# A change to a kernel

A Trainium2 kernel in raw Bass for eight cores. Each change is traced through the code before it is run; then its result is given, and at the end why.

## The inputs

From the reference program:

~~~python
D_MODEL = 1024
BATCH = 4
SEQ = 4096
DEPTH = 1
ATTN_HEADS = 4
ATTN_HEAD_DIM = 64
ATTN_WIDTH = ATTN_HEADS * 2 * ATTN_HEAD_DIM
CONV_WIDTH = D_MODEL // 2
CONV_K = 3
Q_BLOCK = 128
NORM_EPS = 1e-6
LAMBDA_PARAM_STD = 0.1
IN_SPLITS = (
    ATTN_WIDTH,
    ATTN_WIDTH,
    ATTN_WIDTH,
    ATTN_WIDTH,
    CONV_WIDTH,
    CONV_WIDTH,
    CONV_WIDTH,
    CONV_WIDTH,
    D_MODEL,
    D_MODEL,
)
IN_COLS = sum(IN_SPLITS)
kernel_name = "hybrid_diffattn_shortconv_gated_merge"
def setup_inputs(seed: int = 0) -> dict:
    key = jax.random.key(seed)
    ks = jax.random.split(key, 16)
    f32 = jnp.float32
    nrm = lambda k, shape, s: jax.random.normal(k, shape, f32) * s
    return {
        "x": nrm(ks[0], (BATCH, SEQ, D_MODEL), 1.0),
        "w_in": nrm(ks[1], (DEPTH, D_MODEL, IN_COLS), D_MODEL ** -0.5),
        "lambda_q1": nrm(ks[2], (DEPTH, ATTN_HEAD_DIM), LAMBDA_PARAM_STD),
        "lambda_k1": nrm(ks[3], (DEPTH, ATTN_HEAD_DIM), LAMBDA_PARAM_STD),
        "lambda_q2": nrm(ks[4], (DEPTH, ATTN_HEAD_DIM), LAMBDA_PARAM_STD),
        "lambda_k2": nrm(ks[5], (DEPTH, ATTN_HEAD_DIM), LAMBDA_PARAM_STD),
        "subln_gain": 1.0 + nrm(ks[6], (DEPTH, 2 * ATTN_HEAD_DIM), 0.02),
        "conv_w": nrm(ks[7], (DEPTH, CONV_K, CONV_WIDTH), CONV_K ** -0.5),
        "w_attn_o": nrm(ks[8], (DEPTH, ATTN_WIDTH, D_MODEL), ATTN_WIDTH ** -0.5),
        "w_conv_o": nrm(ks[9], (DEPTH, CONV_WIDTH, D_MODEL), CONV_WIDTH ** -0.5),
        "b_merge": nrm(ks[10], (DEPTH, 2 * D_MODEL), 0.01),
        "w_out": nrm(ks[11], (DEPTH, D_MODEL, D_MODEL), D_MODEL ** -0.5),
        "g_pre": 1.0 + nrm(ks[12], (DEPTH, D_MODEL), 0.02),
        "g_post": 1.0 + nrm(ks[13], (DEPTH, D_MODEL), 0.02),
    }
~~~

## The kernel

This version passes the check below. Parts that the changes do not touch are left out, as marked.

~~~python
import contextlib
import math
import ml_dtypes
import numpy as np
import concourse.bass as bass
import concourse.mybir as mybir
from concourse.bass_utils import run_bass_kernel_spmd
F32 = mybir.dt.float32
BF16 = mybir.dt.bfloat16
AF = mybir.ActivationFunctionType
ALU = mybir.AluOpType
D = 1024
KC = 8
NT = 4096
NOWN = 2048
NB = 16
EPS = 1e-6
LAM_INIT = 0.8 - 0.6 * math.exp(-0.3 * 0)
SLOPES = [2.0 ** (-8.0 * (i + 1) / 4) for i in range(4)]
# ... lines 20 to 34 stand in the diff
BACKLOG = 3.5
AHEAD_MAX = 0.5
CONV_LAG = 1
TAP_RANK = 5
# ... lines 39 to 50 stand in the diff
    def diag(dl, place=None):
        return [(4 * s + dl, [(qb, qb if place is None else place) for qb in range(dl, 4)], True)]
# ... lines 53 to 59 left out
GROUPS = [(s, h) for one, two in ((3, 0), (2, 1)) for h in range(4) for s in (one, two)]
S_ORDER = [3, 0, 2, 1]
UNITS = []
# ... lines 63 to 66 left out
NG = len(GROUPS)
PIECES = [(n, kds) for n in range(NU) for kds in PIECE_KDS]
# ... lines 69 to 71 left out
    return sum(len(cols) for _, cols, _ in UNITS[n][3])
def exp_calls(p):
    n, kds = PIECES[p]
    _, s, h, segs, _, _ = UNITS[n]
# ... lines 76 to 91 stand in the diff
    for j, cols, dg in segs:
        for k, (qb, cb) in enumerate(cols):
# ... lines 94 to 100 left out
def width(k):
    return 32 if k == NSTAT - 1 else 128 * len(STAT[k])
def deal_blocks():
    order = {"pe": [], "act": [], "dve": [], "pool": []}
    clock = {"pe": 0.0, "act": 0.0, "dve": 0.0, "pool": 0.0}
    lag = {"pe": 0.3, "act": 0.25, "dve": 0.25, "pool": 0.3}
# ... lines 107 to 122 stand in the diff
        end[item] = clock[eng] + lag[eng]
    def when(*items):
        t = 0.0
        for it in items:
            if it not in end:
                return None
# ... lines 129 to 136 stand in the diff
        def offer(rank, item, cost, *need):
            t = when(*need)
# ... lines 139 to 152 stand in the diff
                    t = when(block_in(n))
                    if t is not None:
# ... lines 155 to 210 stand in the diff
            assert now < 1000.0
            continue
        t, rank, item, cost = min(ready, key=lambda c: c[1])
        did(eng, item, cost)
        kind = item[0]
        if kind == "part":
            step[item[1]] += 1
            if item[2] == 3:
                value = item[1] + 1
        elif kind == "value":
            value += 1
        elif kind == "tile":
            tiles.append(item[1])
        else:
# ... lines 225 to 232 stand in the diff
    for h in range(1, 4):
        out += [("k", 1, 3, h)] + [("k", 0, t, h) for t in range(4)] + [("q", 0, t, h) for t in S_ORDER]
# ... lines 235 to 243 left out
def deal():
    order = {"pe": [], "act": [], "dve": [], "pool": []}
    clock = {"pe": 0.0, "act": 0.0, "dve": 0.0, "pool": 0.0}
    lag = {"pe": 0.22, "act": 0.13, "dve": 0.13, "pool": 0.15}
    end = {}
    def did(eng, item, cost):
        order[eng].append(item)
        clock[eng] += cost
        end[item] = clock[eng] + lag[eng]
# ... lines 253 to 267 left out
    nx = {"qk": 0, "av": 0, "exp": 0, "z": 0, "tr": 0, "mask": 0, "comb": 0, "w": 0, "conv": 0}
# ... lines 269 to 313 left out
    while True:
# ... lines 315 to 317 left out
        eng = min(clock, key=lambda k: (clock[k], k))
        now = clock[eng]
        cands = []
# ... lines 321 to 439 left out
        if eng == "act":
# ... lines 441 to 462 left out
            if not ready:
                times = [c[0] for c in cands]
                clock["act"] = max(now + 0.02, min(times + [now + 0.3]))
                continue
            ready.sort(key=lambda c: c[1])
# ... lines 468 to 474 stand in the diff
            elif item[0] == "copy_a":
                raws.pop(0)
                did("act", item, 0.45)
# ... lines 478 to 481 left out
        if eng == "dve":
            for item in vec:
                kind = item[0]
                rank = 5
# ... lines 486 to 595 left out
        for item in pool_q:
# ... lines 597 to 612 left out
        item, cost = ready[0][1:]
# ... lines 614 to 622 left out
        self.engine = engine
        self.seen = {}
    def wait_ge(self, sem, value):
        if self.seen.get(id(sem), 0) < value:
            self.seen[id(sem)] = value
            self.engine.wait_ge(sem, value)
def build_program():
    nc = bass.Bass("TRN2", target_bir_lowering=False)
    def din(name, shape, dt=F32):
        return nc.dram_tensor(name, list(shape), dt, kind="ExternalInput").ap()
    x_perm = din("x_perm", [NT, D])
# ... lines 634 to 656 left out
    for item in order["pe"]:
        if item[0] in ("av", "avm"):
# ... lines 659 to 669 left out
    with contextlib.ExitStack() as st:
        K = 1024
        ARENA_BYTES = 212736
        arena = st.enter_context(nc.sbuf_tensor("arena", [128, ARENA_BYTES // 2], BF16))
        psum = st.enter_context(nc.psum_tensor("psum", [128, 8, 512], F32))
        def reg(off, nbytes, dt):
            assert off + nbytes <= ARENA_BYTES, (off, nbytes)
            a = arena[:, off // 2:(off + nbytes) // 2]
            return a.bitcast(F32) if dt == F32 else a
        def bank(b):
            return psum[:, b, :]
# ... lines 681 to 683 left out
        def take(n):
            nonlocal o
            r = o
            o += (n + 63) // 64 * 64
            return r
        identb = reg(take(256), 256, BF16)
        mask = reg(take(1024), 1024, BF16).rearrange("p (a q) -> p a q", a=4)
        fsc = reg(take(64), 32, F32)
# ... lines 692 to 694 left out
        small = reg(take(512), 512, F32)
        cw = reg(take(48), 48, F32)
        bm = reg(take(64), 64, F32)
        stats = reg(take(1024), 1024, F32)
# ... lines 699 to 705 stand in the diff
        assert g_off + 4160 <= 9 * K + 512
        assert o <= 9 * K + 512, o
        o = 9 * K + 512
        hTo = reg(take(32 * K), 32 * K, BF16).rearrange("p (a b) -> p a b", a=KC)
        hTh = reg(take(512), 512, BF16).rearrange("p (a b) -> p a b", a=KC)
        v_off = take(33280)
        V = reg(v_off, 33280, BF16).rearrange("p (j h e) -> p j h e", j=32, h=4)
        kt_off = take(32 * K)
        KT = [reg(kt_off + h * 8 * K, 8 * K, BF16) for h in range(4)]
# ... lines 715 to 717 left out
        pt_off = take(12 * K)
# ... lines 719 to 724 left out
        PT = [reg(a, 4 * K, BF16).rearrange("p (a q) -> p a q", a=4) for a in (pt_off, pt_off + 4 * K, pt_off + 8 * K, spare_off)[:NPT]]
        late_ring = [take(2 * K), take(2 * K)]
        r0 = o
        take(20 * K)
        hTp = [reg(take(8 * K), 8 * K, BF16).rearrange("p (a b) -> p a b", a=KC) for _ in range(2)]
# ... lines 730 to 742 stand in the diff
        o = r0
        ring = [reg(a, 2 * K, BF16).rearrange("p (a b) -> p a b", a=KC) for a in [take(2 * K) for _ in range(4)] + late_ring]
# ... lines 745 to 761 left out
        ostage = [reg(a, 4 * K, F32) for a in (wz_off, wz_off + 4 * K, sz_off, spare_off)]
# ... lines 763 to 768 stand in the diff
        S_E2 = small[:, 7:8]
        S_NLAM = small[:, 8:9]
        S_NEGH = small[:, 12:16]
        S_R = [small[:, 16 + 8 * i:24 + 8 * i] for i in range(2)]
        S_L = [small[:, 32 + 8 * i:40 + 8 * i] for i in range(2)]
        S_LL = [small[:, 48 + 8 * i:56 + 8 * i] for i in range(2)]
# ... lines 775 to 786 stand in the diff
        d_wk = [sem(f"wk_landed{h}") for h in range(4)]
# ... lines 788 to 793 left out
        d_xres = [sem(f"xres_landed{b}") for b in range(NOS)]
# ... lines 795 to 807 stand in the diff
        s_normed = sem("columns_normed")
        s_vmm = sem("values_summed")
        s_v = sem("values_stored")
        s_kqmm = sem("keys_summed")
        s_kq = sem("keys_stored")
# ... lines 813 to 854 left out
        def x_source(n):
            kd, i = BLOCKS[n]
# ... lines 857 to 869 stand in the diff
            if what == "k":
                c0 = (kd * 4 + t) * 512
                return KT[h][:, c0:c0 + 512]
            return QT[h][:, t * 512:(t + 1) * 512]
# ... lines 874 to 881 left out
        def partner_keys_used(t):
            return max(k for k, x in enumerate(KQ_EARLY) if x[0] == "k" and x[1:3] == (1, t)) + 1
        def sync_program(engine):
# ... lines 885 to 903 stand in the diff
            engine.dma_start(out=cw, in_=cw_d).then_inc(d_const, 16)
            engine.dma_start(out=bm, in_=bm_d).then_inc(d_const, 16)
            engine.dma_start(out=gainb, in_=gsub.partition_broadcast(128)).then_inc(d_const, 16)
# ... lines 907 to 912 stand in the diff
                if n < NB:
                    if n >= NOS:
                        sp.wait_ge(s_oadd, n - NOS + 1)
                    engine.dma_start(out=xres[n % NOS], in_=x_perm[OUT[n] * 128:(OUT[n] + 1) * 128, :]).then_inc(d_xres[n % NOS], 16)
            sp.wait_ge(s_cgate, 16)
            sp.wait_ge(s_out, NSIDE)
            for n in range(NOS):
                residual(n)
            for n in range(NB - 1):
                sp.wait_ge(s_oadd, n + 1)
                engine.dma_start(out=out_own[OUT[n] * 128:(OUT[n] + 1) * 128, :], in_=ostage[n % NOS]).then_inc(d_out[n % NOS], 16)
                residual(n + NOS)
            sp.wait_ge(s_tail, 4)
            i = OUT[NB - 1]
            engine.dma_start(out=out_own[i * 128:(i + 1) * 128, 0:512], in_=ostage[(NB - 1) % NOS][:, 0:512]).then_inc(d_last[0], 16)
            for b in range(NOS):
                sp.wait_ge(d_out[b], 16 * len(range(b, NB - 1, NOS)))
            sp.wait_ge(d_last[0], 16)
# ... lines 931 to 956 stand in the diff
                kd, i = BLOCKS[n]
# ... lines 958 to 960 left out
                for kc in steps:
                    pe.wait_ge(d_wv[kc // 2], 16)
                    h = hTo[:, kc, i * 128:(i + 1) * 128] if kd == 0 else hTp[(i // 4) % 2][:, kc, (i % 4) * 128:(i % 4 + 1) * 128]
                    mm = engine.matmul(bank(value_bank(n)), lhsT=h, rhs=wv[kc // 2][:, kc % 2, :], start=(kc == 0), stop=(kc == KC - 1))
                if kc == KC - 1:
                    mm.then_inc(s_vmm, 1)
            def kq_step(what, kd, t, h, bk, kc):
                if (what, h) in KQ_RING and (what, kd, t, h) in KQ_LATE:
                    w = ring[KQ_RING[what, h]]
                else:
                    w = wk[h] if what == "k" else wq[h]
                rhs = hTo[:, kc, t * 512:(t + 1) * 512] if kd == 0 else hTp[t % 2][:, kc, :]
# ... lines 973 to 995 stand in the diff
                block_ready(n)
            pe.wait_ge(s_v, 2 * NB)
            pe.wait_ge(s_kq, len(KQ_EARLY))
            def scores(p):
                n, kds = PIECES[p]
                _, s, h, segs, _, _ = UNITS[n]
                for what, kd, t, hh in KQ_LATE:
                    if hh == h and (what == "k" or t == s):
                        pe.wait_ge(s_out, side_at["kq", what, kd, t, hh] + 1)
# ... lines 1005 to 1134 left out
            for n in range(NB):
# ... lines 1136 to 1143 left out
                for half in range(2):
                    for j in range(KC):
                        mm = engine.matmul(bank(b0 + half), lhsT=yT[:, j, i * 128:(i + 1) * 128], rhs=wo[:, j, half * 512:(half + 1) * 512],
                                           start=(j == 0), stop=(j == KC - 1))
                    mm.then_inc(s_omm, 1)
# ... lines 1149 to 1186 stand in the diff
            def exponentials(p):
                n = PIECES[p][0]
# ... lines 1189 to 1197 stand in the diff
                slot = tanh_slot(x)
# ... lines 1199 to 1206 left out
                engine.activation(out=tt[slot], in_=bank(SIDE_BANK[i]), func=AF.Tanh, scale=0.5).then_inc(s_tanh, 1)
# ... lines 1208 to 1230 left out
            for n in range(NB - 1):
                b0 = 2 * (n % 4)
                act.wait_ge(s_omm, 2 * n + 2)
                engine.activation(out=junkf.rearrange("p (a n) -> p a n", a=2), in_=psum[:, b0:b0 + 2, :], func=AF.Square,
                                  accum_out=ssf[:, n:n + 1]).then_inc(s_osq, 1)
# ... lines 1236 to 1239 left out
            for half in range(2):
                act.wait_ge(s_omm, 2 * n + half + 1)
                engine.activation(out=junkf[:, half * 512:half * 512 + 512], in_=bank(b0 + half), func=AF.Square,
                                  accum_out=ssf[:, n + half:n + half + 1]).then_inc(s_osq, 1)
            act.wait_ge(s_tail, 3)
            out_root(n)
            act.wait_ge(s_tail, 5)
            i = OUT[n]
# ... lines 1248 to 1294 stand in the diff
                    store_values(item[1])
                if item == ("store", NBLK - 5):
                    ve.wait_ge(d_const, 112)
                    engine.scalar_tensor_tensor(out=lam_t[:, 0:64], in0=lamt[:, 0:64], scalar=1.0, in1=lamt[:, 64:128],
                                                op0=ALU.mult, op1=ALU.mult, accum_out=S_S1).then_inc(s_lamsum, 1)
                    engine.scalar_tensor_tensor(out=lam_t[:, 64:128], in0=lamt[:, 128:192], scalar=1.0, in1=lamt[:, 192:256],
                                                op0=ALU.mult, op1=ALU.mult, accum_out=S_S2).then_inc(s_lamsum, 1)
                    engine.tensor_scalar(out=gainb, in0=gainb, scalar1=float(0.5 * (1.0 - LAM_INIT)), scalar2=None,
                                         op0=ALU.mult).then_inc(s_scaled, 1)
# ... lines 1304 to 1497 left out
            for half in range(2):
                cols = slice(half * 512, half * 512 + 512)
                engine.scalar_tensor_tensor(out=ostage[b][:, cols], in0=ostage[b][:, cols], scalar=rsf[:, n:n + 1], in1=xres[b][:, cols],
                                            op0=ALU.mult, op1=ALU.add).then_inc(s_tail, 1)
        def gpsimd_program(engine):
            po = Once(engine)
# ... lines 1504 to 1547 stand in the diff
                src = w_y[src[1]] if isinstance(src, tuple) else w_chunk[src]
# ... lines 1549 to 1551 left out
            po.wait_ge(s_vmm, 2 * NB)
# ... lines 1553 to 1657 left out
        hi = bf(f)
        lo = bf(f - hi.astype(np.float32))
        per_r.append((mask, f.reshape(128, 8), np.ascontiguousarray(np.stack([hi, lo], axis=3).reshape(128, 16))))
# ... lines 1661 to 1664 left out
        x_perm = np.ascontiguousarray(np.concatenate([xb[r::2], xb[1 - r::2]], axis=0).reshape(NT, D))
# ... lines 1666 to 1672 left out
        in_maps.append(dict(x_perm=x_perm, x_turn=x_turn, x_halo=x_halo, mask=per_r[r][0], fsc=per_r[r][1], fone=per_r[r][2],
                            **shared))
# ... lines 1675 to 1681 left out
~~~

## The check

Each version is built for the chip and then run in the instruction-level simulator with its race detector on. The run must end, and the outputs must be finite and agree with the reference within bounds. A version can fail by a data race, a semaphore race, a deadlock, NaN or inf, wrong values, a read of memory that it has not written, or a refusal by the build. The simulator fills memory that was never written with NaN and refuses most reads of bytes that still belong to an earlier tile.

## Change 1, to the kernel above

~~~diff
--- before.py
+++ after.py
@@ -20,15 +20,15 @@
 NPT = 4
 NZ = 2
 NR = 6
-NX = 10
+NX = 8
+NTOK = 2
 NOS = 4
 FIRST = 4
-FULL = 4
-SINGLE = 12
+SINGLE = 8
 EARLY_TILES = 30
-X_AT = (4.4, 7.0, 10.0, 14.0, 18.0, 21.0, 24.5, 28.0, 31.5, 35.0)
-WEIGHT_AT = {"v": (9.0, 11.5, 14.0, 16.5), "k": (20.0, 23.0, 26.5, 30.0), "q": (33.5, 37.0)}
-RECIPROCAL = 0.0045
+X_AT = (4.6, 9.0, 12.0, 14.5, 19.5, 23.0, 26.5, 30.0)
+TOKENS_AT = (38.0, 40.0)
+WEIGHT_AT = {"v": (9.0, 13.5, 16.0, 18.0), "k": (21.5, 25.0, 28.5, 32.0), "q": (34.0, 38.0)}
 PIECE_KDS = ((0,), (1,))
 Z_AHEAD = 0
 PACE = 0.05
@@ -39,12 +39,26 @@
 JOIN_LEAD = 0.35
 BLOCKS = []
 for t_ in range(4):
-    BLOCKS += [(0, 4 * t_ + d_) for d_ in range(4)] + [(1, 4 * t_ + d_) for d_ in range(4)]
+    BLOCKS += [(1, 4 * t_ + d_) for d_ in range(4)] + [(0, 4 * t_ + d_) for d_ in range(4)]
 BLOCKS.append((2, 0))
 NBLK = len(BLOCKS)
-STAT = [[n] for n in range(SINGLE)] + [[n, n + 1] for n in range(SINGLE, NBLK - 1, 2)] + [[NBLK - 1]]
+OWN = [n for n in range(NBLK) if BLOCKS[n][0] != 1]
+PARTNER = [n for n in range(NBLK) if BLOCKS[n][0] == 1]
+BY_TOKENS = PARTNER[FIRST:]
+HALVED = [n for n in range(NBLK) if n not in BY_TOKENS]
+STAT = [[n] for n in HALVED if n < SINGLE]
+for n_ in HALVED[len(STAT):-1:2]:
+    STAT.append([n_, n_ + 1])
+STAT.append([NBLK - 1])
 STAT_OF = {n: k for k, blocks in enumerate(STAT) for n in blocks}
 NSTAT = len(STAT)
+RAW = [[n] for n in PARTNER[:FIRST]] + [PARTNER[k:k + 2] for k in range(FIRST, len(PARTNER), 2)]
+RAW_OF = {n: k for k, blocks in enumerate(RAW) for n in blocks}
+NORM_COUNT, normed_ = {}, 0
+for k_ in range(FIRST, NSTAT):
+    normed_ += KC
+    for n_ in STAT[k_]:
+        NORM_COUNT[n_] = normed_
 def group_units(s):
     def full(j):
         return [(j, [(qb, qb) for qb in range(4)], False)]
@@ -76,16 +90,14 @@
     at = {}
     for j, cols, _ in segs:
         for qb, cb in cols:
-            at[cb] = float(SLOPES[h] * 256.0 * (j - (4 * s + qb if h == 0 else 4 * s + 1.5)))
+            at[cb] = (float(SLOPES[h] * 256.0 * (j - (4 * s + qb if h == 0 else 4 * s + 1.5))), j if kds == (1,) else None)
     runs = []
     for cb in sorted(at):
         if runs and runs[-1][1] == cb and runs[-1][2] == at[cb]:
             runs[-1][1] = cb + 1
         else:
             runs.append([cb, cb + 1, at[cb]])
-    if len(runs) == 1:
-        return [(2 * kd, 2 * kd + 2, *runs[0]) for kd in kds]
-    return [(2 * kds[0], 2 * kds[-1] + 2, *r_) for r_ in runs]
+    return [(2 * kds[0], 2 * kds[-1] + 2, c0, c1, *b) for c0, c1, b in runs]
 def av_list(n, kds, masked):
     _, s, h, segs, first, _ = UNITS[n]
     order = []
@@ -107,16 +119,18 @@
     end = {}
     for n in range(NX):
         end["x", n] = X_AT[n]
-    nx = {"square": 0, "hi": FULL, "root": 0, "lo": FULL, "norm": 0, "store": 0, "sum": 0, "tree": FULL, "copy": 0}
+    for r in range(NTOK):
+        end["tokens", BY_TOKENS[r]] = TOKENS_AT[r]
+    nx = {"square": 0, "raw": 0, "token": 0, "troot": 0, "root": 0, "norm": FIRST, "scale": 0, "store": 0, "spread": 0, "tree": 0, "copy": 0}
     step = {n: 0 for n in range(FIRST)}
-    must = [("k", 0, 0, 0)]
+    must = []
     for t in range(4):
-        must += [("k", 0, t, 0)] * (t > 0) + [("q", 0, t, 0)] + [("k", 1, t, h) for h in range(4) if t < 3 or h == 0]
+        must += [("k", 1, t, h) for h in range(4) if t < 3 or h == 0] + [("k", 0, t, 0), ("q", 0, t, 0)]
     more = [x for t in range(4) for x in [("k", 0, t, h) for h in range(1, 4)] + [("q", 0, t, 1)]]
     tiles = []
     value = 0
     def chunk(x):
-        return 2 * x[2] + x[1]
+        return 2 * x[2] + 1 - x[1]
     def did(eng, item, cost):
         order[eng].append(item)
         clock[eng] = round(clock[eng] + cost, 6)
@@ -129,8 +143,15 @@
             t = max(t, end[it])
         return t
     def block_in(n):
-        return ("norm", STAT_OF[n])
-    while nx["norm"] < NSTAT or value < NBLK - 1 or len(tiles) < EARLY_TILES or nx["copy"] < len(tiles) or nx["store"] < NBLK - 1:
+        return ("raw", RAW_OF[n]) if n in RAW_OF else ("norm", STAT_OF[n])
+    free, loaded = {}, [NX]
+    def next_x(n):
+        free[n + NX] = clock[eng] + lag[eng] + 3.5
+        while loaded[0] < NBLK and loaded[0] in free:
+            end["x", loaded[0]] = max(end["x", loaded[0] - 1] + 2.0, free[loaded[0]])
+            loaded[0] += 1
+    while (nx["norm"] < NSTAT or value < NBLK - 1 or len(tiles) < EARLY_TILES or nx["copy"] < len(tiles) or nx["store"] < NBLK - 1
+           or nx["raw"] < len(RAW)):
         eng = min(clock, key=lambda k: (clock[k], k))
         now = clock[eng]
         cands = []
@@ -139,14 +160,11 @@
             if t is not None:
                 cands.append((t, rank, item, cost))
         if eng == "pe":
-            mm = 0.2158 * (2 if now < 13.0 else 1)
-            k = nx["sum"]
+            mm = 0.2158 * (2 if now < 16.0 else 1)
+            k = nx["spread"]
             if k < NSTAT:
-                need = [("root", k - 2)] if k >= 2 else []
-                if k < FULL:
-                    offer(0, ("sum", k), 8 * mm, ("square", k), *need)
-                else:
-                    offer(0, ("sum", k), width(k) / 1200.0 + 0.1, ("lo", k), *need)
+                need = [("root" if k - 2 < FIRST else "norm", k - 2)] if k >= 2 else []
+                offer(0, ("spread", k), 0.6 if k < FIRST else width(k) / 600.0 + 0.1, *[("tree", n) for n in STAT[k]], *need)
             for n in range(FIRST):
                 q = step[n]
                 if q < 4 and all(step[m] > q or (m > n and step[m] >= 0) for m in range(n)):
@@ -155,56 +173,67 @@
                         cands.append((max(t, WEIGHT_AT["v"][q]), 1 + n, ("part", n, q), 2 * mm))
             n = value
             if FIRST <= n < NBLK - 1:
-                offer(10 * STAT_OF[n // 4 * 4] + 8, ("value", n), 8 * mm + 0.05, block_in(n), ("store", n - 2))
+                offer(40 * (n // 4) + 8, ("value", n), 8 * mm + 0.05, block_in(n), ("store", n - 2))
             if value >= FIRST and len(tiles) < EARLY_TILES:
                 for rank, x in [(0, x) for x in must if x not in tiles] + [(1000, x) for x in more if x not in tiles]:
                     c = chunk(x)
                     need = [block_in(n) for n in range(4 * c, 4 * c + 4)]
                     if len(tiles) >= 4:
                         need.append(("copy", len(tiles) - 4))
-                    else:
+                    elif len(tiles) >= 2:
                         need.append(("store", FIRST - 1))
                     left = EARLY_TILES - len(tiles) - sum(1 for y in must if y not in tiles)
                     t = when(*need)
                     if t is not None and (rank == 0 or left > 0):
-                        cands.append((max(t, WEIGHT_AT[x[0]][x[3]]), rank + 10 * STAT_OF[4 * c] + 9, ("tile", x), 8 * mm + 0.05))
+                        cands.append((max(t, WEIGHT_AT[x[0]][x[3]]), rank + 40 * c + 9, ("tile", x), 8 * mm + 0.05))
         elif eng == "act":
-            n = nx["square"]
-            if n < NBLK:
-                need = [("x", n)]
-                if n >= 2:
-                    need.append(("sum", n - 2) if n - 2 < FULL else ("tree", n - 2))
-                offer(2, ("square", n), 1.01 if n < NBLK - 1 else 0.4, *need)
-            k = nx["hi"]
-            if k < NSTAT:
-                offer(1, ("hi", k), 0.11 + width(k) / 1200.0, ("tree", STAT[k][-1]), ("sum", k - 2))
             k = nx["root"]
             if k < NSTAT:
-                offer(0, ("root", k), 0.11 + width(k) / 1200.0, ("sum", k), *([("norm", k - 2)] if k >= 2 else []))
+                offer(0, ("root", k), 0.3 if k < FIRST else 0.21 + width(k) / 1200.0, ("spread", k), *([("norm", k - 2)] if k >= FIRST + 2 else []))
             k = nx["copy"]
             if k < len(tiles):
-                offer(1.5, ("copy", k), 0.54, ("tile", tiles[k]))
+                offer(1, ("copy", k), 0.55, ("tile", tiles[k]))
+            k = nx["raw"]
+            if k < len(RAW):
+                need = [("x", n) for n in RAW[k]]
+                i = BLOCKS[RAW[k][0]][1]
+                if i >= 8:
+                    t2 = i // 4 - 2
+                    need += [("value", n) if n >= FIRST else ("part", n, 3) for n in range(8 * t2, 8 * t2 + 4)]
+                    need += [("tile", x) for x in must if x[0:3] == ("k", 1, t2)]
+                offer(3 + 10 * RAW[k][0], ("raw", k), KC * (0.15 + 128 * len(RAW[k]) / 1200.0), *need)
+            n = nx["square"]
+            if n < len(HALVED):
+                need = [("x", HALVED[n])]
+                if n >= 2:
+                    need.append(("tree", HALVED[n - 2]))
+                offer(2 + 10 * HALVED[n] - 40 * (n >= FIRST), ("square", HALVED[n]), 1.06 if HALVED[n] < NBLK - 1 else 0.4, *need)
+            n = nx["troot"]
+            if n < len(BY_TOKENS):
+                offer(0.5, ("troot", BY_TOKENS[n]), 0.3, ("token", BY_TOKENS[n]))
+            n = nx["token"]
+            if n < len(BY_TOKENS):
+                offer(4 + 10 * BY_TOKENS[n], ("token", BY_TOKENS[n]), 1.06, ("tokens", BY_TOKENS[n]))
         elif eng == "dve":
-            k = nx["lo"]
-            if k < NSTAT:
-                offer(0, ("lo", k), 0.13 + width(k) / 960.0, ("hi", k), ("sum", k - 2))
+            n = nx["scale"]
+            if n < len(PARTNER):
+                m = PARTNER[n]
+                offer(0, ("scale", m), 0.45, ("root", STAT_OF[m]) if m in STAT_OF else ("troot", m))
             n = nx["store"]
             if n < NBLK - 1:
-                offer(1, ("store", n), 0.72, ("part", n, 3) if n < FIRST else ("value", n))
+                need = [("scale", n)] if n in RAW_OF else []
+                offer(1, ("store", n), 0.72, ("part", n, 3) if n < FIRST else ("value", n), *need)
             k = nx["norm"]
             if k < NSTAT:
-                need = [("root", k)]
-                kd, i = BLOCKS[STAT[k][0]]
-                if kd == 1 and i >= 8:
-                    t2 = i // 4 - 2
-                    need += [("value", n) if n >= FIRST else ("part", n, 3) for n in range(8 * t2 + 4, 8 * t2 + 8)]
-                    need += [("tile", x) for x in must if x[0:3] == ("k", 1, t2)]
-                offer(2, ("norm", k), 0.2 + width(k) * RECIPROCAL + KC * (0.062 + width(k) / 960.0), *need)
+                offer(2, ("norm", k), 0.2 + width(k) * 0.0073 + KC * (0.13 + width(k) / 960.0), ("root", k))
         else:
             n = nx["tree"]
-            if n < NBLK:
-                k = STAT_OF[n]
-                offer(0, ("tree", n), 2.6 if n < NBLK - 1 else 1.0, ("square", n), *([("lo", k - 4)] if k >= FULL + 4 else []))
+            if n < len(HALVED):
+                need = [("square", HALVED[n])]
+                k = STAT_OF[HALVED[n]]
+                if k >= 4:
+                    need.append(("spread", k - 4))
+                offer(0, ("tree", HALVED[n]), 2.7 if HALVED[n] < NBLK - 1 else 1.0, *need)
         ready = [c for c in cands if c[0] <= now]
         if not ready:
             clock[eng] = round(max(now + 0.02, min([c[0] for c in cands] + [now + 0.3])), 6)
@@ -225,8 +254,14 @@
             nx[kind] += 1
         if kind == "norm":
             for n in STAT[item[1]]:
-                if n + NX < NBLK:
-                    end["x", n + NX] = max(end["x", n + NX - 1] + 1.9, end[item] + 3.5)
+                next_x(n)
+        elif kind == "raw":
+            for n in RAW[item[1]]:
+                next_x(n)
+        elif kind == "token":
+            r = nx["token"] - 1 + NTOK
+            if r < len(BY_TOKENS):
+                end["tokens", BY_TOKENS[r]] = max(end["tokens", BY_TOKENS[r - 1]] + 2.0, end[item] + 3.5)
     return order, tiles
 def late_tiles(early):
     out = []
@@ -468,7 +503,7 @@
             item = ready[0][2]
             if item[0] == "exp":
                 nx["exp"] += 1
-                did("act", item, sum(0.117 + (a1 - a0) * (c1 - c0) * 128 / 1200.0 for a0, a1, c0, c1, _ in exp_calls(item[1])))
+                did("act", item, sum(0.117 + (a1 - a0) * (c1 - c0) * 128 / 1200.0 for a0, a1, c0, c1, _, _ in exp_calls(item[1])))
                 n = PIECES[item[1]][0]
                 if n in MASKED and item[1] == PIECES_OF[n][-1]:
                     vec.append(("mask", n))
@@ -699,7 +734,7 @@
         hpair = reg(take(128), 128, F32).rearrange("p (b n) -> p b n", b=NB)
         hcc = reg(take(128), 128, F32)
         gcol = reg(take(64), 32, F32)
-        onesb = reg(take(256), 256, BF16)
+        take(256)
         g_off = take(4 * K)
         gpost = reg(g_off, 4 * K, F32)
         raw = reg(g_off, 4160, F32).rearrange("p (m q e) -> p m q e", m=2, q=4)
@@ -730,13 +765,12 @@
         wk = [reg(take(2 * K), 2 * K, BF16).rearrange("p (a b) -> p a b", a=KC) for _ in range(4)]
         wq = [reg(take(2 * K), 2 * K, BF16).rearrange("p (a b) -> p a b", a=KC) for _ in range(2)]
         wv = [reg(take(2 * K), 2 * K, BF16).rearrange("p (a b) -> p a b", a=2) for _ in range(4)]
-        xr = reg(pt_off, 40 * K, F32).rearrange("p (n a b) -> p n a b", n=NX, a=KC)
+        xr = reg(pt_off, 32 * K, F32).rearrange("p (n a b) -> p n a b", n=NX, a=KC)
+        xtok = [reg(pt_off + (32 + 4 * i) * K, 4 * K, F32) for i in range(NTOK)]
         assert pt_off + 40 * K <= r0 + 13 * K
         squares = [reg(qt_off + (2 + i) * 4 * K, 4 * K, F32) for i in range(2)]
         sums = [reg(kt_off + a, K, F32) for a in (15 * K, 23 * K, 31 * K, 11 * K)]
         roots = [reg(r0 + (15 + i) * K, K, F32) for i in range(2)]
-        rms = [reg(r0 + (17 + i) * K, K, F32) for i in range(2)]
-        sum_hi, sum_lo = [[reg(take(512), 512, BF16) for _ in range(2)] for _ in range(2)]
         lam_t = reg(r0 + 19 * K + 512, 512, F32)
         onesf = reg(r0 + 19 * K, 512, F32)
         assert o <= ARENA_BYTES, o
@@ -763,6 +797,7 @@
         xres = [reg(side_off + i * 4 * K, 4 * K, F32) for i in range(NOS)]
         junkf = reg(pt_off, 2 * K, BF16)
         S_EPSD = small[:, 0:1]
+        S_EPS64 = small[:, 1:2]
         S_S1 = small[:, 4:5]
         S_S2 = small[:, 5:6]
         S_E1 = small[:, 6:7]
@@ -775,12 +810,17 @@
         S_SS = [small[:, 64 + 4 * i:68 + 4 * i] for i in range(2)]
         S_MS = [small[:, 72 + 4 * i:76 + 4 * i] for i in range(2)]
         S_RS = [small[:, 80 + 4 * i:84 + 4 * i] for i in range(2)]
+        ssp = stats[:, 0:16]
+        sdp = stats[:, 16:32]
+        rk = stats[:, 32:48]
+        fscn = stats[:, 48:112]
         ssf = stats[:, 120:152]
         sdf = stats[:, 152:168]
         rsf = stats[:, 168:184]
         def sem(name):
             return st.enter_context(nc.semaphore("s_" + name))
         d_x = [sem(f"x_landed{b}") for b in range(NX)]
+        d_xtok = [sem(f"tokens_landed{i}") for i in range(NTOK)]
         d_gcol = sem("gain_landed")
         d_fsc = sem("fsc_landed")
         d_wv = [sem(f"wv_landed{q}") for q in range(4)]
@@ -795,13 +835,15 @@
         d_out = [sem(f"out_stored{b}") for b in range(NOS)]
         d_last = [sem(f"last_stored{b}") for b in range(2)]
         s_eps = sem("eps_set")
-        s_onesb = sem("ones_set")
         s_onesf = sem("wide_ones_set")
         s_square = sem("block_squared")
         s_level = sem("square_sums_halved")
         s_sum = sem("square_sums")
-        s_hi = sem("sums_rounded")
-        s_lo = sem("sums_rest")
+        s_raw = sem("columns_gained")
+        s_token = sem("tokens_squared")
+        s_troot = sem("token_roots")
+        s_rk = sem("token_reciprocals")
+        s_scale = sem("token_scales")
         s_sqmm = sem("sums_spread")
         s_root = sem("sums_root")
         s_recip = sem("sums_reciprocal")
@@ -857,13 +899,14 @@
             return x_halo if kd == 2 else x_turn[kd * 16 + i]
         def tokens_of(n):
             return 32 if BLOCKS[n][0] == 2 else 128
-        def normed(n):
-            return KC * (STAT_OF[n] + 1)
-        def wait_sums(queue, n):
-            if n < FULL:
-                queue.wait_ge(s_sqmm, n + 1)
+        def wait_block(queue, n):
+            if n in RAW_OF:
+                queue.wait_ge(s_raw, KC * (RAW_OF[n] + 1))
             else:
-                queue.wait_ge(s_sum, n - FULL + 1)
+                queue.wait_ge(s_normed, NORM_COUNT[n])
+        def value_scale(n):
+            kd, i = BLOCKS[n]
+            return fscn[:, 4 * i:4 * i + 4] if kd == 1 else fsc[:, 0:4]
         def x_landed(n):
             return 16 * (n // NX + 1)
         def kq_dst(what, kd, t, h):
@@ -885,19 +928,32 @@
             sp = Once(engine)
             def x_load(n):
                 if n >= NX:
-                    sp.wait_ge(s_normed, normed(n - NX))
+                    wait_block(sp, n - NX)
+                    if n - NX in HALVED:
+                        sp.wait_ge(s_square, HALVED.index(n - NX) + 1)
                 w = KC * tokens_of(n)
                 engine.dma_start(out=xr[:, n % NX, :, :].rearrange("p a b -> p (a b)")[:, 0:w], in_=x_source(n)).then_inc(d_x[n % NX], 16)
+            def token_load(n):
+                r = BY_TOKENS.index(n)
+                i = BLOCKS[n][1]
+                if r >= NTOK:
+                    sp.wait_ge(s_token, r - NTOK + 1)
+                engine.dma_start(out=xtok[r % NTOK], in_=x_perm[NOWN + i * 128:NOWN + (i + 1) * 128, :]).then_inc(d_xtok[r % NTOK], 16)
             x_load(0)
             engine.dma_start(out=gcol, in_=gpre_d).then_inc(d_gcol, 16)
             engine.dma_start(out=fsc, in_=fsc_d).then_inc(d_fsc, 16)
             x_load(1)
+            sp.wait_ge(d_wv[0], 16)
             x_load(2)
-            sp.wait_ge(d_wv[0], 16)
             x_load(3)
             sp.wait_ge(d_wv[2], 16)
-            for n in range(4, NX):
-                x_load(n)
+            x_load(4)
+            sp.wait_ge(d_wk[0], 16)
+            x_load(5)
+            sp.wait_ge(d_wk[1], 16)
+            x_load(6)
+            sp.wait_ge(d_wk[2], 16)
+            x_load(7)
             engine.dma_start(out=fone, in_=fone_d).then_inc(d_const, 16)
             engine.dma_start(out=mask, in_=mask_d.rearrange("p (a q) -> p a q", a=4)).then_inc(d_const, 16)
             engine.dma_start(out=lamt, in_=lamv.partition_broadcast(128)).then_inc(d_const, 16)
@@ -907,6 +963,8 @@
             engine.dma_start(out=identb, in_=identb_d).then_inc(d_const, 16)
             for n in range(NX, NBLK):
                 x_load(n)
+                if n in BY_TOKENS:
+                    token_load(n)
             sp.wait_ge(s_comb, 4 * NG)
             engine.dma_start(out=gpost, in_=gpost_d.partition_broadcast(128)).then_inc(d_gpost, 16)
             def residual(n):
@@ -931,26 +989,21 @@
             sp.wait_ge(d_last[1], 16)
         def tensor_program(engine):
             pe = Once(engine)
-            def sums_of_block(n):
-                pe.wait_ge(s_onesf, 1)
-                pe.wait_ge(s_square, n + 1)
-                if n >= 2:
-                    pe.wait_ge(s_root, n - 1)
-                for kc in range(KC):
-                    mm = engine.matmul(bank(n % 2)[:, 0:128], lhsT=onesf, rhs=squares[n % 2][:, kc * 128:(kc + 1) * 128],
-                                       start=(kc == 0), stop=(kc == KC - 1))
-                mm.then_inc(s_sqmm, 1)
             def sums_spread(k):
                 w = sum(tokens_of(n) for n in STAT[k])
-                pe.wait_ge(s_onesb, 1)
-                pe.wait_ge(s_hi, k - FULL + 1)
-                pe.wait_ge(s_lo, k - FULL + 1)
-                if k >= 2:
+                pe.wait_ge(s_onesf, 1)
+                pe.wait_ge(s_sum, HALVED.index(STAT[k][-1]) + 1)
+                if k >= FIRST + 2:
+                    pe.wait_ge(s_normed, KC * (k - 1 - FIRST))
+                elif k >= 2:
                     pe.wait_ge(s_root, k - 1)
-                engine.matmul(bank(k % 2)[:, 0:w], lhsT=onesb, rhs=sum_hi[k % 2][:, 0:w], start=True, stop=False)
-                engine.matmul(bank(k % 2)[:, 0:w], lhsT=onesb, rhs=sum_lo[k % 2][:, 0:w], start=False, stop=True).then_inc(s_sqmm, 1)
+                if k < FIRST:
+                    mm = engine.matmul(bank(k % 2)[:, 0:1], lhsT=sums[k % 4][:, 0:128], rhs=onesf[:, 0:1], start=True, stop=True)
+                else:
+                    mm = engine.matmul(bank(k % 2)[:, 0:w], lhsT=onesf, rhs=sums[k % 4][:, 0:w], start=True, stop=True)
+                mm.then_inc(s_sqmm, 1)
             def block_ready(n):
-                pe.wait_ge(s_normed, normed(n))
+                wait_block(pe, n)
             def value_bank(n):
                 return 2 + n if n < FIRST else 2 + n % 2
             def values(n, steps=range(KC)):
@@ -973,23 +1026,23 @@
                 return engine.matmul(bank(bk), lhsT=w[:, kc, :], rhs=rhs, start=(kc == 0), stop=(kc == KC - 1))
             tile = 0
             for item in BLOCK_ORDER["pe"]:
-                if item[0] == "sum":
-                    (sums_of_block if item[1] < FULL else sums_spread)(item[1])
+                if item[0] == "spread":
+                    sums_spread(item[1])
                 elif item[0] == "part":
                     values(item[1], range(2 * item[2], 2 * item[2] + 2))
                 elif item[0] == "value":
                     values(item[1])
                 else:
                     what, kd, t, h = item[1]
-                    if tile < 4:
+                    if 2 <= tile < 4:
                         pe.wait_ge(s_v, FIRST)
                     if tile >= 4:
                         pe.wait_ge(s_kq, tile - 3)
                     pe.wait_ge((d_wk if what == "k" else d_wq)[h], 16)
-                    for b in range(8 * t + 4 * kd, 8 * t + 4 * kd + 4):
+                    for b in range(8 * t + 4 - 4 * kd, 8 * t + 8 - 4 * kd):
                         block_ready(b)
                     for kc in range(KC):
-                        mm = kq_step(what, kd, t, h, 4 + tile % 4, kc)
+                        mm = kq_step(what, kd, t, h, 4 + (tile + 2) % 4, kc)
                     mm.then_inc(s_kqmm, 1)
                     tile += 1
             for n in range(NBLK):
@@ -1149,38 +1202,61 @@
         def scalar_program(engine):
             act = Once(engine)
             def square(n):
-                if n >= NBLK:
-                    return
                 w = KC * tokens_of(n)
+                r = HALVED.index(n)
                 act.wait_ge(d_x[n % NX], x_landed(n))
-                if n >= 2:
-                    wait_sums(act, n - 2)
-                engine.activation(out=squares[n % 2][:, 0:w], in_=xr[:, n % NX, :, :].rearrange("p a b -> p (a b)")[:, 0:w],
+                if r >= 2:
+                    act.wait_ge(s_sum, r - 1)
+                engine.activation(out=squares[r % 2][:, 0:w], in_=xr[:, n % NX, :, :].rearrange("p a b -> p (a b)")[:, 0:w],
                                   func=AF.Square).then_inc(s_square, 1)
-            def round_sums(k):
-                w = sum(tokens_of(n) for n in STAT[k])
-                wait_sums(act, STAT[k][-1])
-                act.wait_ge(s_sqmm, k - 1)
-                engine.copy(out=sum_hi[k % 2][:, 0:w], in_=sums[k % 4][:, 0:w]).then_inc(s_hi, 1)
+            def gain_columns(k):
+                n0, nb = RAW[k][0], len(RAW[k])
+                i = BLOCKS[n0][1]
+                act.wait_ge(d_gcol, 16)
+                for n in RAW[k]:
+                    act.wait_ge(d_x[n % NX], x_landed(n))
+                if i >= 8:
+                    act.wait_ge(s_kqmm, partner_keys_used(i // 4 - 2))
+                    act.wait_ge(s_vmm, 8 * (i // 4 - 2) + 4)
+                for kc in range(KC):
+                    dst = hTp[(i // 4) % 2][:, kc, (i % 4) * 128:(i % 4 + nb) * 128].rearrange("p (a b) -> p a b", b=128)
+                    engine.activation(out=dst, in_=xr[:, n0 % NX:n0 % NX + nb, kc, :], func=AF.Copy, scale=gcol[:, kc:kc + 1]).then_inc(s_raw, 1)
+            def square_tokens(n):
+                r, i = BY_TOKENS.index(n), BLOCKS[n][1]
+                act.wait_ge(d_xtok[r % NTOK], 16 * (r // NTOK + 1))
+                engine.activation(out=xtok[r % NTOK], in_=xtok[r % NTOK], func=AF.Square, accum_out=ssp[:, i:i + 1]).then_inc(s_token, 1)
+            def token_root(n):
+                r, i = BY_TOKENS.index(n), BLOCKS[n][1]
+                act.wait_ge(s_eps, 3)
+                act.wait_ge(s_token, r + 1)
+                engine.activation(out=sdp[:, i:i + 1], in_=ssp[:, i:i + 1], func=AF.Sqrt, bias=S_EPS64, scale=64.0 / D).then_inc(s_troot, 1)
             def root(k):
                 w = sum(tokens_of(n) for n in STAT[k])
-                act.wait_ge(s_eps, 1)
+                act.wait_ge(s_eps, 3)
                 act.wait_ge(s_sqmm, k + 1)
-                if k >= 2:
-                    act.wait_ge(s_recip, k - 1)
+                if k < FIRST:
+                    i = BLOCKS[STAT[k][0]][1]
+                    engine.activation(out=sdp[:, i:i + 1], in_=bank(k % 2)[:, 0:1], func=AF.Sqrt, bias=S_EPS64, scale=64.0 / D).then_inc(s_root, 1)
+                    return
+                if k >= FIRST + 2:
+                    act.wait_ge(s_recip, k - 1 - FIRST)
                 engine.activation(out=roots[k % 2][:, 0:w], in_=bank(k % 2)[:, 0:w], func=AF.Sqrt, bias=S_EPSD, scale=1.0 / D).then_inc(s_root, 1)
             for item in BLOCK_ORDER["act"]:
                 if item[0] == "square":
                     square(item[1])
-                elif item[0] == "hi":
-                    round_sums(item[1])
+                elif item[0] == "raw":
+                    gain_columns(item[1])
+                elif item[0] == "token":
+                    square_tokens(item[1])
+                elif item[0] == "troot":
+                    token_root(item[1])
                 elif item[0] == "root":
                     root(item[1])
                 else:
                     tile = item[1]
                     what, kd, t, h = KQ_EARLY[tile]
                     act.wait_ge(s_kqmm, tile + 1)
-                    engine.copy(out=kq_dst(what, kd, t, h), in_=bank(4 + tile % 4)).then_inc(s_kq, 1)
+                    engine.copy(out=kq_dst(what, kd, t, h), in_=bank(4 + (tile + 2) % 4)).then_inc(s_kq, 1)
             act.wait_ge(s_lamsum, 2)
             engine.activation(out=S_E1, in_=S_S1, func=AF.Exp).then_inc(s_lamexp, 1)
             engine.activation(out=S_E2, in_=S_S2, func=AF.Exp).then_inc(s_lamexp, 1)
@@ -1189,9 +1265,9 @@
                 act.wait_ge(s_score, p + 1)
                 if n >= NPT:
                     act.wait_ge(s_av, unit_rank[n - NPT])
-                for a0, a1, c0, c1, bias in exp_calls(p):
+                for a0, a1, c0, c1, bias, j in exp_calls(p):
                     ins = engine.activation(out=PT[n % NPT][:, a0:a1, c0 * 128:c1 * 128], in_=psum[:, a0:a1, c0 * 128:c1 * 128],
-                                            func=AF.Exp, bias=bias, scale=0.125)
+                                            func=AF.Exp, bias=bias, scale=0.125 if j is None else rk[:, j:j + 1])
                 ins.then_inc(s_prob, 1)
             def side_tanh(i):
                 x = SIDES[i]
@@ -1248,47 +1324,48 @@
             engine.dma_start(out=out_own[i * 128:(i + 1) * 128, 512:1024], in_=ostage[n % NOS][:, 512:1024]).then_inc(d_last[1], 16)
         def vector_program(engine):
             ve = Once(engine)
-            def rest_of_sums(k):
-                w = sum(tokens_of(n) for n in STAT[k])
-                ve.wait_ge(s_hi, k - FULL + 1)
-                ve.wait_ge(s_sqmm, k - 1)
-                engine.tensor_tensor(out=sum_lo[k % 2][:, 0:w], in0=sums[k % 4][:, 0:w], in1=sum_hi[k % 2][:, 0:w], op=ALU.subtract).then_inc(s_lo, 1)
             def norm(k):
                 w = sum(tokens_of(n) for n in STAT[k])
-                nt, n0 = tokens_of(STAT[k][0]), STAT[k][0]
+                n0 = STAT[k][0]
                 kd, i = BLOCKS[n0]
                 ve.wait_ge(s_root, k + 1)
-                engine.reciprocal(out=rms[k % 2][:, 0:w], in_=roots[k % 2][:, 0:w]).then_inc(s_recip, 1)
-                ve.wait_ge(s_recip, k + 1)
+                rms = bank(k % 2)[:, 256:256 + w]
+                engine.reciprocal(out=rms, in_=roots[k % 2][:, 0:w]).then_inc(s_recip, 1)
+                ve.wait_ge(s_recip, k + 1 - FIRST)
                 ve.wait_ge(d_gcol, 16)
-                if kd == 1 and i >= 8:
-                    ve.wait_ge(s_kqmm, partner_keys_used(i // 4 - 2))
-                    ve.wait_ge(s_vmm, 8 * (i // 4 - 2) + 8)
                 for kc in range(KC):
-                    if kd == 0:
-                        dst = hTo[:, kc, i * 128:i * 128 + w]
-                    elif kd == 1:
-                        dst = hTp[(i // 4) % 2][:, kc, (i % 4) * 128:(i % 4) * 128 + w]
-                    else:
-                        dst = hTh[:, kc, :]
                     if kd == 2:
+                        dst, in1 = hTh[:, kc, :], rms
                         src = xr[:, n0 % NX, :, :].rearrange("p a b -> p (a b)")[:, kc * 32:kc * 32 + 32]
                     else:
+                        dst = hTo[:, kc, i * 128:i * 128 + w].rearrange("p (a b) -> p a b", b=128)
                         src = xr[:, n0 % NX:n0 % NX + len(STAT[k]), kc, :]
-                        dst = dst.rearrange("p (a b) -> p a b", b=128)
-                    in1 = rms[k % 2][:, 0:w] if kd == 2 else rms[k % 2][:, 0:w].rearrange("p (a b) -> p a b", b=128)
+                        in1 = rms.rearrange("p (a b) -> p a b", b=128)
                     engine.scalar_tensor_tensor(out=dst, in0=src, scalar=gcol[:, kc:kc + 1], in1=in1, op0=ALU.mult,
                                                 op1=ALU.mult).then_inc(s_normed, 1)
+            def scale_tokens(n):
+                r, i = PARTNER.index(n), BLOCKS[n][1]
+                if r < FIRST:
+                    ve.wait_ge(s_root, r + 1)
+                else:
+                    ve.wait_ge(s_troot, r - FIRST + 1)
+                engine.reciprocal(out=rk[:, i:i + 1], in_=sdp[:, i:i + 1]).then_inc(s_rk, 1)
+                ve.wait_ge(s_rk, r + 1)
+                ve.wait_ge(d_fsc, 16)
+                engine.tensor_scalar(out=value_scale(n), in0=fsc[:, 4:8], scalar1=rk[:, i:i + 1], scalar2=8.0, op0=ALU.mult,
+                                     op1=ALU.mult).then_inc(s_scale, 1)
             def store_values(n):
                 kd, i = BLOCKS[n]
                 ve.wait_ge(d_fsc, 16)
                 ve.wait_ge(s_vmm, n + 1)
-                fb = fsc[:, kd * 4:kd * 4 + 4].unsqueeze(2).broadcast_to([128, 4, 128])
+                if kd == 1:
+                    ve.wait_ge(s_scale, PARTNER.index(n) + 1)
+                fb = value_scale(n).unsqueeze(2).broadcast_to([128, 4, 128])
                 engine.tensor_tensor(out=V[:, kd * 16 + i, :, 0:128], in0=bank(2 + n if n < FIRST else 2 + n % 2).rearrange("p (h e) -> p h e", h=4), in1=fb,
                                      op=ALU.mult).then_inc(s_v, 1)
             for item in BLOCK_ORDER["dve"]:
-                if item[0] == "lo":
-                    rest_of_sums(item[1])
+                if item[0] == "scale":
+                    scale_tokens(item[1])
                 elif item[0] == "norm":
                     norm(item[1])
                 else:
@@ -1504,44 +1581,48 @@
             engine.memset(S_EPSD, EPS).then_inc(s_eps, 1)
             engine.memset(S_NEGH, -0.5).then_inc(s_eps, 1)
             engine.memset(onesf, 1.0).then_inc(s_onesf, 1)
-            engine.memset(onesb, 1.0).then_inc(s_onesb, 1)
+            engine.memset(S_EPS64, 64.0 * EPS).then_inc(s_eps, 1)
             po.wait_ge(d_x[0], 16)
             for q in range(4):
                 engine.dma_start(out=wv[q], in_=w_wide[0][:, q * 1024:(q + 1) * 1024].rearrange("p (a b) -> p a b", a=2)).then_inc(d_wv[q], 16)
             def halve_squares(n):
                 w = tokens_of(n)
-                sq = squares[n % 2]
+                r = HALVED.index(n)
+                sq = squares[r % 2]
                 k = STAT_OF[n]
                 c0 = 128 * (n - STAT[k][0])
-                n0 = n - FULL
-                po.wait_ge(s_square, n + 1)
+                po.wait_ge(s_square, r + 1)
                 engine.tensor_tensor(out=sq[:, 0:4 * w], in0=sq[:, 0:4 * w], in1=sq[:, 4 * w:8 * w], op=ALU.add).then_inc(s_level, 1)
-                po.wait_ge(s_level, 2 * n0 + 1)
+                po.wait_ge(s_level, 2 * r + 1)
                 engine.tensor_tensor(out=sq[:, 0:2 * w], in0=sq[:, 0:2 * w], in1=sq[:, 2 * w:4 * w], op=ALU.add).then_inc(s_level, 1)
-                po.wait_ge(s_level, 2 * n0 + 2)
-                if k >= FULL + 4:
-                    po.wait_ge(s_lo, k - FULL - 3)
+                po.wait_ge(s_level, 2 * r + 2)
+                if k >= 4:
+                    po.wait_ge(s_sqmm, k - 3)
                 engine.tensor_tensor(out=sums[k % 4][:, c0:c0 + w], in0=sq[:, 0:w], in1=sq[:, w:2 * w], op=ALU.add).then_inc(s_sum, 1)
             def key_weight(h):
                 engine.dma_start(out=wk[h], in_=w_chunk[4 + h].rearrange("p (a b) -> p a b", a=KC)).then_inc(d_wk[h], 16)
             def query_weight(h):
                 engine.dma_start(out=wq[h], in_=w_chunk[h].rearrange("p (a b) -> p a b", a=KC)).then_inc(d_wq[h], 16)
-            key_weight(0)
-            for n in range(FULL, NBLK):
-                if n < FULL + 3:
-                    po.wait_ge(d_x[n], 16)
-                    key_weight(n - FULL + 1)
-                elif n < FULL + 5:
-                    po.wait_ge(d_x[n], 16)
-                    query_weight(n - FULL - 3)
+            for r, n in enumerate(HALVED):
+                if r in (2, 3):
+                    po.wait_ge(d_wv[2 * r - 3], 16)
+                    key_weight(r - 2)
+                elif r in (4, 5):
+                    po.wait_ge(d_wk[r - 4], 16)
+                    key_weight(r - 2)
+                elif r in (6, 7):
+                    po.wait_ge(d_wk[r - 4], 16)
+                    query_weight(r - 6)
                 halve_squares(n)
-                if n == 12:
+                if r == 10:
                     po.wait_ge(d_const, 112)
                     for kd in range(2):
                         engine.tensor_copy(out=V[:, kd * 16:kd * 16 + 16, :, 128:130],
                                            in_=fone[:, kd * 8:kd * 8 + 8].rearrange("p (h e) -> p h e", h=4).unsqueeze(1).broadcast_to(
                                                [128, 16, 4, 2])).then_inc(s_ones, 1)
-            po.wait_ge(s_normed, KC * NSTAT)
+            po.wait_ge(s_raw, KC * len(RAW))
+            po.wait_ge(s_token, len(BY_TOKENS))
+            po.wait_ge(s_normed, KC * (NSTAT - FIRST))
             engine.dma_start(out=wz, in_=w_wide[1].rearrange("p (a b) -> p a b", a=KC)).then_inc(d_wz, 16)
             def weight(w):
                 src = w_order[w]
~~~

### Trace

1. The diff, hunk by hunk.
   - Constants: NX 10 to 8, NTOK=2, SINGLE=8, new X_AT, TOKENS_AT and WEIGHT_AT.
   - BLOCKS puts partner blocks (kd 1) first in each group of eight. New lists OWN, PARTNER, BY_TOKENS, HALVED, STAT, RAW, NORM_COUNT.
   - exp_calls carries a key block j.
   - deal_blocks: items sum/hi/lo go; spread, raw, token, troot and scale come, with new ranks and x arrival times.
   - deal: tuple width only.
   - SBUF: onesb, rms, sum_hi and sum_lo go. xr has 8 slots, xtok two; ssp, sdp, rk, fscn lie in stats. New semaphores d_xtok, s_raw, s_token, s_troot, s_rk, s_scale.
   - SP: x_load waits, token_load, staggered first loads.
   - PE: one fp32 spread per STAT entry; tile bank becomes 4+(tile+2)%4.
   - ACT: gain_columns, square_tokens, token_root, scale rk in exp.
   - DVE: norm with rms in PSUM, scale_tokens, per-block value scale.
   - Pool: every HALVED block is halved; weight loads move.

2. Lists. Block n is kd 1 when n%8<4. PARTNER = 0-3, 8-11, 16-19, 24-27. BY_TOKENS = 8-11, 16-19, 24-27. HALVED = 0-7, 12-15, 20-23, 28-31, 32 (21 entries). STAT = eight singles, pairs [12,13] to [30,31], then [32]: NSTAT=15. RAW = four singles and six pairs. NORM_COUNT[4]=8 and NORM_COUNT[12]=40, agreeing with `s_normed` incremented KC times per norm from k=4.

3. PSUM banks 0 and 1. Does rms at `bank(k % 2)[:, 256:256 + w]` meet the next spread? sums_spread(6) waits `s_normed` 8*(6-1-4)=8, after norm(4), the last reader of bank 0. spreads 4 and 5 wait `s_root` 3 and 4, the roots of 2 and 3. root(6) waits `s_recip` 1, so roots[0] is free. The DVE access in norm(4) follows `s_root` 5, after ACT's read. norm takes one tensor from PSUM (rms) and one from SBUF (xr), within the one-PSUM-input rule of the Trainium skill's PSUM page. These close.

4. Sums and squares. halve_squares writes sums[k%4] after `s_sqmm` k-3, the spread of k-4. square r waits `s_sum` r-1, the halving of r-2. Both close.

5. Early tiles. Tiles 0 and 1 use banks 6 and 7, which no value part touches (banks 2-5). Tiles 2 and 3 use banks 4 and 5 after `s_v` FIRST. Tile 4 waits `s_kq` 1. Later values use banks 2 and 3. This closes.

6. Startup loads. SP waits `d_wk[2]` before x_load(7). Pool issues key_weight(2) at r=4, after halving block 3. That needs x3 only, loaded earlier. No cycle here.

7. Slot reuse. x_load(8) waits `s_raw` 8 and `s_square` 1; x_load(12) waits `s_normed` 8. Both cover the readers of their slots. token_load(10) has r=2 and waits `s_token` 1; token_load(11) has r=3 and waits `s_token` 2.

8. SP issues its queue in program order:
   `for n in range(NX, NBLK): x_load(n)` then `if n in BY_TOKENS: token_load(n)`.
   Hence x8, tok8, x9, tok9, x10, (s_token>=1) tok10, x11, (s_token>=2) tok11, x12. x_load(12) cannot issue before ACT has finished token(8) and token(9). Does ACT's order place anything needing x12 before token(9)? The model must be run by hand, because its x times carry no dependence on tokens.

9. Model arrivals. X_AT[7]=30. next_x gives `max(end["x", loaded[0] - 1] + 2.0, free[loaded[0]])`. Raws 0-3 finish near 7.7, 12.4, 15.5 and 19, so free[8..11] lie far below 32. Then x8=32, x9=34, x10=36, x11=38. x12 = max(40, free[12]), where free[12] follows norm(4). Square(4) starts at about 19.5 and its tree ends near 23.9. With spread and root, norm(4) (0.2+0.93+2.1, about 3.2) ends near 30. free[12] is about 33 to 34, leaving about 6 us of margin even with PE and DVE work in the way. So x12=40.0 exactly. free[13], about 37, leaves x13=42.

10. Token arrivals: `TOKENS_AT = (38.0, 40.0)`, so token(8) is ready at 38.0 and token(9) at 40.0.

11. ACT ranks. square(12) is index 8: 2+120-40=82. square(13): 92. token(8): 4+80=84. token(9): 4+90=94. raw([8,9]): 83. raw([10,11]): 103. square(12) also needs tree(HALVED[6]=6). Square(6) starts at about 26.5 and tree(6) ends near 31. So square(12) and token(9) both become ready at 40.0.

12. ACT's choices. raw([8,9]) runs about 34 to 37. At 38 token(8) (84) beats raw([10,11]) (103) and runs to about 39.1. raw([10,11]) may start before 40 and hold ACT to about 42. Whenever ACT next chooses at or after 40, both square(12) and token(9) are ready, and `min(ready, key=lambda c: c[1])` takes 82 before 94. Copies, roots and troot(8) only postpone the choice. If the choice falls at 42 or later, square(13) (92) goes ahead of token(9) as well.

13. Could token(9) be placed earlier? Its candidate time is never below 40.0 and the order is taken only from `c[0] <= now`. Could square(12) come later? Only if free[12] or tree(6) passed 40, and steps 9 and 11 leave about 6 and 9 us. The order square(12), then token(9), stands.

14. On the machine: ACT at square(12) waits `d_x[4]` >= 32 (12//8+1=2). That increment comes from x_load(12), behind SP's wait `s_token` >= 2. `s_token` is 1 after token(8), and token(9) stands behind square(12) on ACT's in-order queue. ACT waits for SP and SP for ACT. No other instruction increments either semaphore.

15. Remaining places. gain_columns waits keys and values of tile t2, `8*t2+4`, matching partner blocks first. scale_tokens waits `s_root` r+1 or `s_troot` r-3, and rk is written before V is stored. rk, fscn and ssp end at column 112 of stats, below ssf at 120. spread for k<4 gives a [128,1] column through `lhsT=sums[k % 4]`, right for per-token sums. xtok ends at pt_off+40K, covered by the kept assert. No race or build fault appears here before the stall.

16. Weighing: the cycle of step 14 does not depend on chip timing, only on the fixed order built by deal_blocks and the order of SP's loop. It is met while blocks 8-12 are loaded, before any attention. The residual doubt is the hand-run model, where the margin is several microseconds. The forecast is that the run stalls with ACT and SP waiting on each other.

Verdict before the run: it deadlocks (chance of passing: 6 in 100).

### Result

The version deadlocked.

~~~text
DeadlockException: Deadlock detected!
simulate(): machine quiescent with 5 timeline(s) still parked — deadlock:
  Core 0: SP waits for ACT, ACT waits for SP.
  Core 0: SP is stuck at I-84 (EventSemaphore, just before kernel.py:941): s_tokens_squared (Sem150) is 1 and must be >= 2. ACT I-321 (Activation, kernel.py:1227) would add 1, but comes 7 instructions after I-314, where ACT is stuck; 10 more instructions would add to it.
  Core 0: ACT is stuck at I-314 (EventSemaphore, just before kernel.py:1210): s_x_landed4 (Sem104) is 16 and must be >= 32. SP I-88 (DMACopy, kernel.py:935) would add 16, but comes 4 instructions after I-84, where SP is stuck; 2 more instructions would add to it.
  Core 0: DVE is stuck at I-8298 (EventSemaphore, just before kernel.py:1352): s_token_roots (Sem151) is 1 and must be >= 2. ACT I-325 (Activation, kernel.py:1232) would add 1, but comes 11 instructions after I-314, where ACT is stuck; 10 more instructions would add to it.
  Core 0: PL is stuck at I-10029 (EventSemaphore, just before kernel.py:1595): s_block_squared (Sem146) is 8 and must be >= 9. ACT I-316 (Activation, kernel.py:1210) would add 1, but comes 2 instructions after I-314, where ACT is stuck; 12 more instructions would add to it.
  Core 0: PE is stuck at I-1957 (EventSemaphore, just before kernel.py:1003): s_square_sums (Sem148) is 8 and must be >= 10. PL I-10035 (TensorTensor, kernel.py:1601) would add 1, but comes 6 instructions after I-10029, where PL is stuck; 12 more instructions would add to it.
~~~

## Trying a fix

Steps 8 and 14 found it: SP at I-84 needs `s_tokens_squared` 2 (it is 1), ACT at I-314 needs `s_x_landed4` 32 (it is 16). Token loads can leave SP's queue; ACT, which frees their slots, can issue them without closing a cycle.

~~~diff
--- before.py
+++ after.py
@@ -934,10 +934,4 @@
                 w = KC * tokens_of(n)
                 engine.dma_start(out=xr[:, n % NX, :, :].rearrange("p a b -> p (a b)")[:, 0:w], in_=x_source(n)).then_inc(d_x[n % NX], 16)
-            def token_load(n):
-                r = BY_TOKENS.index(n)
-                i = BLOCKS[n][1]
-                if r >= NTOK:
-                    sp.wait_ge(s_token, r - NTOK + 1)
-                engine.dma_start(out=xtok[r % NTOK], in_=x_perm[NOWN + i * 128:NOWN + (i + 1) * 128, :]).then_inc(d_xtok[r % NTOK], 16)
             x_load(0)
             engine.dma_start(out=gcol, in_=gpre_d).then_inc(d_gcol, 16)
@@ -964,6 +958,4 @@
             for n in range(NX, NBLK):
                 x_load(n)
-                if n in BY_TOKENS:
-                    token_load(n)
             sp.wait_ge(s_comb, 4 * NG)
             engine.dma_start(out=gpost, in_=gpost_d.partition_broadcast(128)).then_inc(d_gpost, 16)
@@ -1222,4 +1214,7 @@
                     dst = hTp[(i // 4) % 2][:, kc, (i % 4) * 128:(i % 4 + nb) * 128].rearrange("p (a b) -> p a b", b=128)
                     engine.activation(out=dst, in_=xr[:, n0 % NX:n0 % NX + nb, kc, :], func=AF.Copy, scale=gcol[:, kc:kc + 1]).then_inc(s_raw, 1)
+            def token_load(r):
+                i = BLOCKS[BY_TOKENS[r]][1]
+                engine.dma_start(out=xtok[r % NTOK], in_=x_perm[NOWN + i * 128:NOWN + (i + 1) * 128, :]).then_inc(d_xtok[r % NTOK], 16)
             def square_tokens(n):
                 r, i = BY_TOKENS.index(n), BLOCKS[n][1]
@@ -1230,4 +1225,6 @@
                 act.wait_ge(s_eps, 3)
                 act.wait_ge(s_token, r + 1)
+                if r + NTOK < len(BY_TOKENS):
+                    token_load(r + NTOK)
                 engine.activation(out=sdp[:, i:i + 1], in_=ssp[:, i:i + 1], func=AF.Sqrt, bias=S_EPS64, scale=64.0 / D).then_inc(s_troot, 1)
             def root(k):
@@ -1246,4 +1243,7 @@
                     square(item[1])
                 elif item[0] == "raw":
+                    if item[1] == FIRST:
+                        for r in range(NTOK):
+                            token_load(r)
                     gain_columns(item[1])
                 elif item[0] == "token":
~~~

SP no longer waits for `s_token`, so x_load(12) needs only earlier blocks. In `deal_blocks`, raw 4 precedes token(8), and rank 0.5 puts each troot before the token square two places later, so every token load precedes its use. The wait in `token_root` protects the slot. The remaining risk is a fault further on in attention that the stall hid, such as an overlap in `stats` or wrong values. Chance of passing: 80 in 100.

The patched version passed the check.

The run confirms that the stall is gone and that no second fault shows in the simulator; the patched version was not run on a chip. The patch cures the fault: `sp.wait_ge(s_token, r - NTOK + 1)` leaves SP's queue, and both kinds of load stay. It gives up issuing tokens beside the x loads: ACT issues them, from raw 4 on. `TOKENS_AT` still dates them without that place in ACT's order and could be tied to it.

## Why change 1 failed

The rule comes from the code: a queue stops at its first unmet wait, so an order fixed by a model can close a cycle when the model dates a load without the waits of the loads in front of it. `next_x` dated x12 with no regard to tokens, while SP's loop put token loads before it. Before the change SP's loop held x loads alone, and each date followed the previous load and the norm that frees the slot. A chip would hang too, since the Trainium skill's page on debugging hangs lists an unsatisfiable set of semaphore waits as a cause.

The trace in hindsight. The forecast of a deadlock was right. Step 12 decided it (82 before 94, both ready at 40.0 by the estimate), and step 14 closed the cycle.

Step 14, "No other instruction increments either semaphore", is false. The message counts 10 more for `s_token` and 2 more for `d_x[4]` (blocks 20 and 28), all behind the stall.

Step 13, "Only if free[12] or tree(6) passed 40", is false. Square(12) also follows square(7) through `nx["square"]`, and x12 follows free[8] to free[11]. The conclusion stands.

Step 6, "needs x3 only", is false. Pool also waits on `d_wk[0]`, loaded at r=2.

Step 2, "Block n is kd 1 when n%8<4", is false for block 32, which is `(2, 0)`; the lists in that step are right. Step 1 calls STAT a new list, but it existed before and is only rebuilt.

Steps 9 to 13 were a hand estimate. The result settles the order they gave, not the times, and the spacing from I-314 to I-321 makes square(13) before token(9) likely. The patched version leaves the dates in `deal_blocks` as they were and passes, so the order they gave was harmful only together with the token waits in SP's queue.

To carry over. When a change adds loads to an in-order DMA queue and fixes another engine's order from a timing model, check that the model dates each load only after the waits of every load in front of it, or that the waits it leaves out close no cycle with the order it gives, and compare ranks where two arrival times tie.
